# A change to a kernel

A Trainium2 kernel in Tile. Each change is traced through the code before it is run; then its result is given, and at the end why.

## The inputs

From the reference program:

~~~python
D_MODEL = 2048
BATCH = 1
SEQ = 256
DEPTH = 1
DEC_BATCH = 8
DEC_SEQ = 4
PAST_LEN = 2048
PAGE_SIZE = 128
D_A = D_MODEL // 2
D_B = D_MODEL
CONV_A_W = 3
CONV_B_W = 4
N_BLOCKS = 16
BLOCK = D_B // N_BLOCKS
C_LRU = 8.0
FFN_HIDDEN = -(-8 * D_MODEL // (3 * 256)) * 256
EPS = 1e-6
IN_COLS = 3 * D_A + 2 * D_B + 2 * D_MODEL
SPLITS = [D_A, 2 * D_A, 3 * D_A, 3 * D_A + D_B, 3 * D_A + 2 * D_B, 3 * D_A + 2 * D_B + D_MODEL]
kernel_name = "hybrid_conv_rglru_decoder_step"
_drawn_inputs = setup_inputs
def setup_inputs(seed: int = 0) -> dict:
    key = jax.random.key(seed)
    ks = jax.random.split(key, 24)
    nrm = lambda k, shape, s: jax.random.normal(k, shape, jnp.float32) * s
    u = jax.random.uniform(ks[10], (DEPTH, D_B), jnp.float32, 0.9, 0.999)
    p = u ** (1.0 / C_LRU)
    lam = jnp.log(p) - jnp.log1p(-p)
    return {
        "x_prompt": nrm(ks[0], (BATCH, SEQ, D_MODEL), 1.0),
        "x_sample": nrm(ks[1], (DEC_BATCH, DEC_SEQ, D_MODEL), 1.0),
        "state_conv_a": nrm(ks[2], (DEPTH, DEC_BATCH, CONV_A_W - 1, D_A), 1.0),
        "state_conv_b": nrm(ks[3], (DEPTH, DEC_BATCH, CONV_B_W - 1, D_B), 1.0),
        "state_lru_h": nrm(ks[4], (DEPTH, DEC_BATCH, D_B), 0.5),
        "w_in": nrm(ks[5], (DEPTH, D_MODEL, IN_COLS), D_MODEL ** -0.5),
        "conv_a_w": nrm(ks[6], (DEPTH, CONV_A_W, D_A), CONV_A_W ** -0.5),
        "w_out_a": nrm(ks[7], (DEPTH, D_A, D_MODEL), D_A ** -0.5),
        "conv_b_w": nrm(ks[8], (DEPTH, CONV_B_W, D_B), CONV_B_W ** -0.5),
        "conv_b_bias": nrm(ks[9], (DEPTH, D_B), 0.02),
        "w_r": nrm(ks[11], (DEPTH, N_BLOCKS, BLOCK, BLOCK), BLOCK ** -0.5),
        "b_r": nrm(ks[12], (DEPTH, D_B), 0.02),
        "w_i": nrm(ks[13], (DEPTH, N_BLOCKS, BLOCK, BLOCK), BLOCK ** -0.5),
        "b_i": nrm(ks[14], (DEPTH, D_B), 0.02),
        "lru_lambda": lam,
        "w_out_b": nrm(ks[15], (DEPTH, D_B, D_MODEL), D_B ** -0.5),
        "w_o": nrm(ks[16], (DEPTH, D_MODEL, D_MODEL), D_MODEL ** -0.5),
        "norm_pre_mix": 1.0 + nrm(ks[17], (DEPTH, D_MODEL), 0.02),
        "norm_post_mix": 1.0 + nrm(ks[18], (DEPTH, D_MODEL), 0.02),
        "norm_pre_ffn": 1.0 + nrm(ks[19], (DEPTH, D_MODEL), 0.02),
        "norm_post_ffn": 1.0 + nrm(ks[20], (DEPTH, D_MODEL), 0.02),
        "w_gate_up": nrm(ks[21], (DEPTH, D_MODEL, 2 * FFN_HIDDEN), D_MODEL ** -0.5),
        "w_down": nrm(ks[22], (DEPTH, FFN_HIDDEN, D_MODEL), FFN_HIDDEN ** -0.5),
    }
def setup_inputs(seed=0):
    import zlib
    import numpy as np
    out = dict(_drawn_inputs(seed))
    spreads = {}
    factors = {'b_r': 8.0,
     'b_i': 7.867,
     'norm_post_mix': 3.451,
     'norm_pre_ffn': 3.521,
     'norm_post_ffn': 4.974}
    for name, (base, spread) in spreads.items():
        noise = np.random.default_rng([zlib.crc32(name.encode()), seed]).standard_normal(out[name].shape)
        drawn = base * np.exp(spread * noise) if base else spread * noise
        out[name] = __import__('jax').numpy.asarray(drawn.astype(out[name].dtype))
    for name, factor in factors.items():
        out[name] = (out[name] * factor).astype(out[name].dtype)
    return out
~~~

## The kernel

This version passes the check below.

~~~python
from contextlib import ExitStack
import concourse.bass as bass
import concourse.tile as tile
from concourse import mybir
from concourse._compat import with_exitstack
F32 = mybir.dt.float32
F32R = mybir.dt.float32r
AF = mybir.ActivationFunctionType
ALU = mybir.AluOpType
P = 128
D_MODEL = 2048
SEQ = 256
NB = 8
NS = 4
T = SEQ + NB * NS
KD = D_MODEL // P
KA = KD // 2
DA = D_MODEL // 2
HID = 5632
KH = HID // P
C_LRU = 8.0
EPS = 1e-6
WARM = 16
NPAD = SEQ + 3 + NB * (NS + 3)
THIRDS = ((0, 16), (16, 32), (32, 44))
A_BG, A_CG, A_X = 0, KA, 2 * KA
B_X = 3 * KA
B_GATE = B_X + KD
GATE_A = B_GATE + KD
GATE_B = GATE_A + KD
ORDER = (("B", 0), ("A", 0), ("B", 1), ("A", 1), ("B", 2), ("A", 2), ("A", 3), ("B", 3))
RIDERS = {"bg_0": "r0", "ga0": "i0", "bg_1": "r1", "ga1": "i1", "bg_2": "r2", "ga2": "i2", "bg_3": "r3", "gb0": "i3"}
def plan():
    out = {}
    def add(name, w, k0, nk, ms, size=4, mmajor=0):
        ks = range(k0, k0 + nk - mmajor)
        order = [[(k, m) for k in ks[c:c + size] for m in range(4)] for c in range(0, len(ks), size)]
        last = [(k, m) for m in range(4) for k in range(k0 + nk - mmajor, k0 + nk)]
        order += [last[c:c + 4 * size] for c in range(0, len(last), 4 * size)]
        out[name] = (w, list(ms), order)
    def ri(name, q, half):
        out[name] = ("w_ri", range(4 * half, 4 * half + 4), [[(q, m) for m in range(4)]])
    for p in range(2):
        for nm, base in (("cg", A_CG), ("ax", A_X), ("bg", A_BG)):
            add(f"{nm}{p}", "w_in", 0, KD, range(base + 4 * p, base + 4 * p + 4), 2 if nm == "cg" and p == 0 else 4)
    for kind, n in ORDER:
        if kind == "A":
            add(f"ga{n}", "w_in", 0, KD, range(GATE_A + 4 * n, GATE_A + 4 * n + 4))
            add(f"ya{n}", "w_out_a", 0, KA, range(4 * n, 4 * n + 4))
        else:
            add(f"bx{n}", "w_in", 0, KD, range(B_X + 4 * n, B_X + 4 * n + 4))
            add(f"bg_{n}", "w_in", 0, KD, range(B_GATE + 4 * n, B_GATE + 4 * n + 4))
    for m in range(4):
        add(f"gb{m}", "w_in", 0, KD, range(GATE_B + 4 * m, GATE_B + 4 * m + 4))
    for m in range(4):
        add(f"yb{m}", "w_out_b", 0, KD, range(4 * m, 4 * m + 4))
    for m in range(4):
        add(f"wo{m}", "w_o", 0, KD, range(4 * m, 4 * m + 4), mmajor=8 if m == 3 else 0)
    for t, (h0, h1) in enumerate(THIRDS):
        for j in range(h0, h1, 2):
            add(f"gu{j}", "w_gate_up", 0, KD, (j, j + 1, KH + j, KH + j + 1))
        for m in range(4):
            add(f"dn{t}_{m}", "w_down", h0, h1 - h0, range(4 * m, 4 * m + 4), mmajor=12 if (t, m) == (2, 3) else 0)
    for q in range(4):
        ri(f"r{q}", q, 0)
        ri(f"i{q}", q, 1)
    return out
def stream():
    groups = plan()
    seq = []
    for name, (w, ms, chunks) in groups.items():
        if w == "w_ri":
            continue
        for c, chunk in enumerate(chunks):
            if c == len(chunks) - 1 and name in RIDERS:
                r = groups[RIDERS[name]]
                seq.append((r[0], r[1], r[2][0]))
            seq.append((w, ms, chunk))
    return seq
PV = {}
_n = 0
for _name, _w in (("g_pre", KD), ("g_pm", KD), ("g_pf", KD), ("g_po", KD), ("caw", 3 * KA), ("cbw", 4 * KD),
                  ("cbb", KD), ("br", KD), ("bi", KD), ("lam", KD), ("sta", KA * NB * 2), ("stb", KD * NB * 3),
                  ("h0", KD * NB)):
    PV[_name] = (_n, _w)
    _n += _w
NPV = _n
@with_exitstack
def hybrid_kernel(ctx: ExitStack, tc: tile.TileContext, xT, pv, wst, yT, na, nb, nh):
    nc = tc.nc
    cp = ctx.enter_context(tc.tile_pool(name="cp", bufs=1))
    wp = ctx.enter_context(tc.tile_pool(name="wp", bufs=3))
    qp = ctx.enter_context(tc.tile_pool(name="qp", bufs=1))
    tp = ctx.enter_context(tc.tile_pool(name="tp", bufs=2))
    ps = ctx.enter_context(tc.tile_pool(name="ps", bufs=4, space=bass.MemoryType.PSUM))
    NQ = 54
    cnt = [0]
    def q2(dt=F32):
        cnt[0] += 1
        return qp.tile([P, 2, T], dt, tag="q2", bufs=NQ, name=f"q{cnt[0]}")
    def bank(half):
        cnt[0] += 1
        return ps.tile([P, T], F32, tag=f"ps{half}", name=f"ps{cnt[0]}")
    pvt = cp.tile([P, NPV], F32, name="pvt")
    with tc.high_priority(offset=7000):
        nc.sync.dma_start(pvt[:, :4 * KD], pv[:, :4 * KD])
    def par(name, i, n=1):
        o = PV[name][0]
        return pvt[:, o + i:o + i + n]
    ones = cp.tile([P, P], F32, name="ones")
    nc.gpsimd.memset(ones, 1.0)
    epst = cp.tile([P, 1], F32, name="epst")
    nc.gpsimd.memset(epst, EPS)
    dummy = cp.tile([P, 1], F32, name="dummy")
    wz = cp.tile([P, T], mybir.dt.bfloat16, name="wz")
    nc.vector.memset(wz, 0.0)
    warm = ps.tile([P, T], F32, tag="ps1", name="warm")
    for i in range(WARM):
        nc.tensor.matmul(warm, wz[:, :P], wz, start=i == 0, stop=i == WARM - 1)
    groups = plan()
    riders = []
    off = [0]
    def prep(n):
        with tc.high_priority(offset=6000):
            raw = wp.tile([P, 2048], F32, tag="raw", bufs=3, name=f"raw{off[0]}")
            nc.sync.dma_start(raw[:, :n], wst[off[0]:off[0] + P * n].rearrange("(p n) -> p n", p=P))
            parts = []
            for c in range(0, n, 1024):
                w = min(1024, n - c)
                hi = wp.tile([P, 1024], F32R, tag="hi", bufs=4, name=f"hi{off[0]}_{c}")
                lo = wp.tile([P, 1024], F32R, tag="lo", bufs=4, name=f"lo{off[0]}_{c}")
                nc.scalar.copy(hi[:, :w], raw[:, c:c + w])
                nc.vector.tensor_tensor(out=lo[:, :w], in0=raw[:, c:c + w], in1=hi[:, :w].bitcast(F32),
                                        op=ALU.subtract)
                parts.append((hi, lo))
        off[0] += P * n
        return parts
    turn = [0]
    def product(name, act, half=None):
        _, ms, chunks = groups[name]
        if half is None:
            half = turn[0]
            turn[0] ^= 1
        banks = [bank(half) for _ in ms]
        total = sum(map(len, chunks))
        seen = {m: 0 for m in range(4)}
        for c, chunk in enumerate(chunks):
            if riders and riders[0][0] == (name, c):
                riders.pop(0)[1](half ^ 1)
            for k, _ in chunk:
                act(k)
            parts = prep(len(chunk) * P)
            runs = []
            for e, (k, m) in enumerate(chunk):
                if runs and runs[-1][0] == k:
                    runs[-1][1].append((m, e))
                else:
                    runs.append((k, [(m, e)]))
            for k, ents in runs:
                xh, xl = act(k)
                for n in range(3):
                    for m, e in ents:
                        w = parts[e // 8][n == 1][:, (e % 8) * P:(e % 8 + 1) * P]
                        nc.tensor.matmul(banks[m], w, xl if n == 2 else xh, start=seen[m] == 0,
                                         stop=seen[m] == 3 * total // 4 - 1)
                        seen[m] += 1
        return banks
    def block_diag(name, xs, half):
        banks = [bank(half) for _ in range(4)]
        (hi, lo), = prep(4 * P)
        for m in range(4):
            xh, xl = (t[:, m % 2] for t in xs[m // 2])
            for n in range(3):
                nc.tensor.matmul(banks[m], (lo if n == 1 else hi)[:, m * P:(m + 1) * P], xl if n == 2 else xh,
                                 start=n == 0, stop=n == 2)
        return banks
    def ride(host, chunk, fn):
        riders.append(((host, chunk), fn))
    def split1(hi, lo, src, scale):
        nc.scalar.activation(hi, src, AF.Copy, scale=scale)
        nc.vector.scalar_tensor_tensor(out=lo, in0=src, scalar=scale, in1=hi.bitcast(F32),
                                       op0=ALU.mult, op1=ALU.subtract)
    def split(src, scale=None):
        hi, lo = q2(F32R), q2(F32R)
        if scale is None:
            nc.scalar.copy(hi, src)
            nc.vector.tensor_tensor(out=lo, in0=src, in1=hi.bitcast(F32), op=ALU.subtract)
        else:
            for j in range(2):
                split1(hi[:, j], lo[:, j], src[:, j], scale[j])
        return hi, lo
    def pair(tiles):
        return lambda kt: (tiles[kt // 2][0][:, kt % 2], tiles[kt // 2][1][:, kt % 2])
    class Stats:
        def __init__(self, name):
            self.acc = tp.tile([P, T], F32, tag="acc", name=f"acc_{name}")
            self.name, self.n = name, 0
        def add(self, src, last=False):
            self.n += 1
            if self.n == 1:
                nc.scalar.activation(self.acc, src, AF.Square)
                return
            sq = tp.tile([P, T], F32, tag="sq", bufs=3, name=f"sq_{self.name}{self.n}")
            nc.scalar.activation(sq, src, AF.Square)
            if last:
                self.tail = sq
            else:
                nc.vector.tensor_tensor(out=self.acc, in0=self.acc, in1=sq, op=ALU.add)
        def rstd(self, half):
            pt = bank(half)
            nc.tensor.matmul(pt, ones, self.acc, start=True, stop=False)
            nc.tensor.matmul(pt, ones, self.tail, start=False, stop=True)
            r, w, t = (tp.tile([P, T], F32, tag=f"rstd{i}", bufs=2 if i == 0 else 1, name=f"rstd{i}_{self.name}")
                       for i in range(3))
            nc.scalar.activation(r, pt, AF.Abs_reciprocal_sqrt, scale=1.0 / D_MODEL, bias=epst)
            nc.vector.tensor_scalar(out=w, in0=pt, scalar1=-0.5 / D_MODEL, scalar2=-0.5 * EPS, op0=ALU.mult, op1=ALU.add)
            nc.vector.tensor_tensor(out=t, in0=w, in1=r, op=ALU.mult)
            nc.vector.tensor_tensor(out=t, in0=t, in1=r, op=ALU.mult)
            nc.vector.scalar_tensor_tensor(out=r, in0=t, scalar=1.5, in1=r, op0=ALU.add, op1=ALU.mult)
            return r
    def preload_rsqrt(after):
        nc.scalar.activation(dummy, after, AF.Abs_reciprocal_sqrt)
    def bc2(r):
        return r.unsqueeze(1).to_broadcast([P, 2, T])
    x, uraw = [], []
    st1 = Stats("x")
    def act_raw(kt):
        while len(x) <= kt // 2:
            k = len(x)
            with tc.high_priority(offset=6000):
                t = q2()
                nc.sync.dma_start(t, xT[:, 2 * k:2 * k + 2, :])
                x.append(t)
                uraw.append(split(t, [par("g_pre", 2 * k + j) for j in range(2)]))
            for j in range(2):
                st1.add(t[:, j], last=2 * k + j == KD - 1)
        return pair(uraw)(kt)
    nat = cp.tile([P, KA, 1 + NB, 2], F32, name="nat")
    nbt = cp.tile([P, KD, 1 + NB, 3], F32, name="nbt")
    nht = cp.tile([P, KD, 1 + NB], F32, name="nht")
    cs = cp.tile([P, KD], F32, name="cs")
    cs2 = cp.tile([P, KD], F32, name="cs2")
    def decay():
        lam = par("lam", 0, KD)
        def small(n):
            return cp.tile([P, KD], F32, name=n)
        ab, e, s, s2, acc, mx = (small(n) for n in ("ab", "le", "ls", "ls2", "lacc", "lmx"))
        nc.scalar.activation(ab, lam, AF.Abs)
        nc.scalar.activation(e, ab, AF.Exp, scale=-1.0)
        nc.vector.tensor_scalar(out=s, in0=e, scalar1=2.0, scalar2=None, op0=ALU.add)
        nc.vector.reciprocal(s, s)
        nc.vector.tensor_tensor(out=s, in0=s, in1=e, op=ALU.mult)
        nc.vector.tensor_tensor(out=s2, in0=s, in1=s, op=ALU.mult)
        nc.vector.tensor_scalar(out=acc, in0=s2, scalar1=1.0 / 19, scalar2=None, op0=ALU.mult)
        for d in range(17, 1, -2):
            nc.vector.scalar_tensor_tensor(out=acc, in0=acc, scalar=1.0 / d, in1=s2, op0=ALU.add, op1=ALU.mult)
        nc.vector.scalar_tensor_tensor(out=acc, in0=acc, scalar=1.0, in1=s, op0=ALU.add, op1=ALU.mult)
        nc.vector.tensor_scalar(out=mx, in0=lam, scalar1=-1.0, scalar2=0.0, op0=ALU.mult, op1=ALU.max)
        nc.vector.scalar_tensor_tensor(out=acc, in0=acc, scalar=2.0, in1=mx, op0=ALU.mult, op1=ALU.add)
        nc.vector.tensor_scalar(out=cs, in0=acc, scalar1=-C_LRU / 2, scalar2=None, op0=ALU.mult)
        nc.vector.tensor_scalar(out=cs2, in0=acc, scalar1=-C_LRU, scalar2=None, op0=ALU.mult)
    def seqs(ap):
        return ap.rearrange("p (b t) -> p b t", b=NB)
    class Padded:
        def __init__(self, w, name, state, new):
            self.w, self.name, self.new = w, name, new
            self.lp = SEQ + w - 1
            self.n = self.lp + NB * (NS + w - 1)
            self.t = tp.tile([P, NPAD], F32, tag="pad", bufs=4, name=f"pad_{name}")
            self.full = seqs(self.t[:, self.lp:self.n])
            self.prompt, self.sample = self.t[:, w - 1:self.lp], self.full[:, :, w - 1:]
            nc.gpsimd.memset(self.t[:, :w - 1], 0.0)
            nc.gpsimd.tensor_copy(self.full[:, :, :w - 1], seqs(state))
        def conv(self, out, taps, bias=None):
            w, lp, n = self.w, self.lp, self.n - self.w + 1
            nc.gpsimd.tensor_copy(self.new[:, 0, :], self.t[:, SEQ:lp])
            nc.gpsimd.tensor_copy(self.new[:, 1:, :], self.full[:, :, NS:])
            c = tp.tile([P, NPAD], F32, tag="cv", bufs=3, name=f"cv_{self.name}")
            if bias is None:
                nc.scalar.activation(c[:, :n], self.t[:, :n], AF.Copy, scale=taps[0])
            else:
                nc.scalar.activation(c[:, :n], self.t[:, :n], AF.Identity, scale=taps[0], bias=bias)
            for k in range(1, w - 1):
                nc.vector.scalar_tensor_tensor(out=c[:, :n], in0=self.t[:, k:k + n], scalar=taps[k], in1=c[:, :n],
                                               op0=ALU.mult, op1=ALU.add)
            nc.vector.scalar_tensor_tensor(out=out[:, :SEQ], in0=self.prompt, scalar=taps[-1], in1=c[:, :SEQ],
                                           op0=ALU.mult, op1=ALU.add)
            nc.vector.scalar_tensor_tensor(out=seqs(out[:, SEQ:]), in0=self.sample, scalar=taps[-1],
                                           in1=seqs(c[:, lp:self.n])[:, :, :NS], op0=ALU.mult, op1=ALU.add)
    u = []
    act_u = pair(u)
    ga = []
    rsq = []
    def first_norm(half):
        r = st1.rstd(half)
        for k in range(8):
            un = q2()
            nc.vector.tensor_tensor(out=un, in0=x[k], in1=bc2(r), op=ALU.mult)
            u.append(split(un, [par("g_pre", 2 * k + j) for j in range(2)]))
        nc.vector.tensor_tensor(out=r, in0=r, in1=r, op=ALU.mult)
        rsq.append(r)
    def rest_of_pv(half):
        nc.sync.dma_start(pvt[:, 4 * KD:], pv[:, 4 * KD:])
    ride("ax0", 0, rest_of_pv)
    ride("ax0", 2, first_norm)
    for p in range(2):
        cgb = product(f"cg{p}", act_raw if p == 0 else act_u)
        cg = [q2() for _ in range(2)]
        for j in range(4):
            nc.scalar.copy(cg[j // 2][:, j % 2], cgb[j])
        axb = product(f"ax{p}", act_raw if p == 0 else act_u)
        if p == 0:
            for j in range(2):
                nc.vector.tensor_tensor(out=cg[j], in0=cg[j], in1=bc2(rsq[0]), op=ALU.mult)
        cv = [q2() for _ in range(2)]
        for j in range(4):
            jj = 4 * p + j
            pad = Padded(3, f"a{jj}", par("sta", jj * NB * 2, NB * 2), nat[:, jj])
            c = cg[j // 2][:, j % 2]
            nc.vector.tensor_tensor(out=pad.prompt, in0=c[:, :SEQ], in1=axb[j][:, :SEQ], op=ALU.mult)
            nc.vector.tensor_tensor(out=pad.sample, in0=seqs(c[:, SEQ:]), in1=seqs(axb[j][:, SEQ:]), op=ALU.mult)
            pad.conv(cv[j // 2][:, j % 2], [par("caw", k * KA + jj) for k in range(3)])
        bgb = product(f"bg{p}", act_u)
        for j in range(4):
            c = cv[j // 2][:, j % 2]
            nc.vector.tensor_tensor(out=c, in0=c, in1=bgb[j], op=ALU.mult)
        for j in range(2):
            ga.append(split(cv[j]))
    nc.gpsimd.dma_start(na, nat)
    decay()
    m1 = []
    def gated_a(m):
        gb = product(f"ga{m}", act_u)
        sg = [q2() for _ in range(2)]
        for j in range(4):
            nc.scalar.activation(sg[j // 2][:, j % 2], gb[j], AF.Sigmoid)
        yb = product(f"ya{m}", pair(ga))
        for j in range(4):
            c = sg[j // 2][:, j % 2]
            nc.vector.tensor_tensor(out=c, in0=c, in1=yb[j], op=ALU.mult)
        m1.extend(sg)
    hb = []
    def conv_b(q, bxb):
        xb, xbs = [], []
        for h in range(2):
            xo = q2()
            for j in range(2):
                jj = 4 * q + 2 * h + j
                src = bxb[2 * h + j]
                pad = Padded(4, f"b{jj}", par("stb", jj * NB * 3, NB * 3), nbt[:, jj])
                nc.scalar.copy(pad.prompt, src[:, :SEQ])
                nc.scalar.copy(pad.sample, seqs(src[:, SEQ:]))
                pad.conv(xo[:, j], [par("cbw", k * KD + jj) for k in range(4)], par("cbb", jj))
            xb.append(xo)
            xbs.append(split(xo))
        return xb, xbs
    def gate(q, name, bias, xbs, half):
        pt = block_diag(f"{name}{q}", xbs, half)
        out = [q2() for _ in range(2)]
        for j in range(4):
            nc.scalar.activation(out[j // 2][:, j % 2], pt[j], AF.Sigmoid, bias=par(bias, 4 * q + j))
        return out
    def lru(q, xb, gl, rt, it):
        for h in range(2):
            r, i = rt[h], it[h]
            sq, e = q2(), q2()
            jj = 4 * q + 2 * h
            for j in range(2):
                nc.scalar.activation(e[:, j], r[:, j], AF.Exp, scale=cs2[:, jj + j:jj + j + 1])
                nc.scalar.activation(r[:, j], r[:, j], AF.Tanh, scale=cs[:, jj + j:jj + j + 1])
            nc.scalar.activation(sq, r, AF.Sqrt, scale=-4.0)
            nc.vector.tensor_scalar(out=e, in0=e, scalar1=0.5, scalar2=0.5, op0=ALU.mult, op1=ALU.add)
            nc.vector.tensor_scalar(out=r, in0=r, scalar1=-1.0, scalar2=1.0, op0=ALU.mult, op1=ALU.add)
            nc.vector.tensor_tensor(out=r, in0=r, in1=e, op=ALU.mult)
            nc.vector.tensor_scalar(out=r, in0=r, scalar1=-1.0, scalar2=2.0, op0=ALU.mult, op1=ALU.add)
            nc.vector.tensor_tensor(out=r, in0=r, in1=e, op=ALU.mult)
            nc.vector.tensor_tensor(out=sq, in0=sq, in1=r, op=ALU.mult)
            nc.vector.tensor_scalar(out=r, in0=r, scalar1=2.0, scalar2=-1.0, op0=ALU.mult, op1=ALU.add)
            nc.vector.tensor_tensor(out=i, in0=i, in1=xb[h], op=ALU.mult)
            nc.vector.tensor_tensor(out=i, in0=i, in1=sq, op=ALU.mult)
            h0 = par("h0", jj * NB, 2 * NB).rearrange("p (j b) -> p j b", j=2)
            t0 = tp.tile([P, 2, NB], F32, tag="t0", name=f"t0_{q}_{h}")
            nc.vector.tensor_tensor(out=t0, in0=r[:, :, SEQ:T:NS], in1=h0, op=ALU.mult)
            nc.vector.tensor_tensor(out=i[:, :, SEQ:T:NS], in0=i[:, :, SEQ:T:NS], in1=t0, op=ALU.add)
            nc.vector.memset(r[:, :, SEQ:T:NS], 0.0)
            nc.vector.memset(r[:, :, 0:1], 0.0)
            hs = sq
            nc.vector.tensor_tensor_scan(out=hs.rearrange("p j t -> p (j t)"), data0=r.rearrange("p j t -> p (j t)"),
                                         data1=i.rearrange("p j t -> p (j t)"), initial=0.0, op0=ALU.mult, op1=ALU.add)
            nc.gpsimd.tensor_copy(nht[:, jj:jj + 2, 0:1], hs[:, :, SEQ - 1:SEQ])
            nc.gpsimd.tensor_copy(nht[:, jj:jj + 2, 1:], hs[:, :, SEQ + NS - 1:T:NS])
            nc.vector.tensor_tensor(out=hs, in0=hs, in1=gl[h], op=ALU.mult)
            hb.append(split(hs))
    def quarter(q):
        xb, xbs = conv_b(q, product(f"bx{q}", act_u))
        rt, gl = [], [q2() for _ in range(2)]
        def r_part(half):
            rt.extend(gate(q, "r", "br", xbs, half))
        def i_part(half):
            lru(q, xb, gl, rt, gate(q, "i", "bi", xbs, half))
        ride(f"bg_{q}", 3, r_part)
        ride(f"ga{q}" if q < 3 else "gb0", 3, i_part)
        bgb = product(f"bg_{q}", act_u)
        for j in range(4):
            nc.scalar.activation(gl[j // 2][:, j % 2], bgb[j], AF.Gelu_apprx_tanh)
    for kind, n in ORDER:
        gated_a(n) if kind == "A" else quarter(n)
    sgb = []
    for m in range(4):
        gb = product(f"gb{m}", act_u)
        sg = [q2() for _ in range(2)]
        for j in range(4):
            nc.scalar.activation(sg[j // 2][:, j % 2], gb[j], AF.Sigmoid)
        sgb += sg
        if m == 0:
            nc.gpsimd.dma_start(nb, nbt)
            nc.gpsimd.dma_start(nh, nht)
    mg = []
    for m in range(4):
        yb = product(f"yb{m}", pair(hb))
        for j in range(4):
            c = sgb[2 * m + j // 2][:, j % 2]
            nc.vector.tensor_tensor(out=c, in0=c, in1=yb[j], op=ALU.mult)
        for j in range(2):
            c = sgb[2 * m + j]
            nc.vector.tensor_tensor(out=c, in0=c, in1=m1[2 * m + j], op=ALU.add)
            mg.append(split(c))
    x1 = []
    for k in range(8):
        t = q2()
        nc.gpsimd.dma_start(t, xT[:, 2 * k:2 * k + 2, :])
        x1.append(t)
    mx = [q2() for _ in range(8)]
    st = Stats("mix")
    for m in range(4):
        ob = product(f"wo{m}", pair(mg))
        for j in range(4):
            jj = 4 * m + j
            st.add(ob[j], last=jj == KD - 1)
            nc.scalar.activation(mx[jj // 2][:, jj % 2], ob[j], AF.Copy, scale=par("g_pm", jj))
        if m == 2:
            preload_rsqrt(mx[5][:, 1, 0:1])
    rstd2 = st.rstd(turn[0] ^ 1)
    st3 = Stats("x1")
    v = []
    for k in range(8):
        hi, lo = q2(F32R), q2(F32R)
        for js in ((0, 1), (1, 2)) if k < 2 else ((0, 2),):
            y, z = mx[k][:, js[0]:js[1]], x1[k][:, js[0]:js[1]]
            r = rstd2.unsqueeze(1).to_broadcast([P, js[1] - js[0], T])
            nc.vector.tensor_tensor(out=y, in0=y, in1=r, op=ALU.mult)
            nc.vector.tensor_tensor(out=z, in0=y, in1=z, op=ALU.add)
            for j in range(*js):
                split1(hi[:, j], lo[:, j], x1[k][:, j], par("g_pf", 2 * k + j))
        v.append((hi, lo))
    rstd3 = []
    ride("gu2", 1, lambda half: rstd3.append(st3.rstd(half)))
    f = [q2() for _ in range(8)]
    stf = Stats("f")
    for t, (h0, h1) in enumerate(THIRDS):
        hh = []
        def swiglu(g, up, sg, su):
            for j in range(2):
                nc.vector.tensor_tensor(out=g[:, j], in0=sg[j], in1=rstd3[0], op=ALU.mult)
                nc.vector.tensor_tensor(out=up[:, j], in0=su[j], in1=rstd3[0], op=ALU.mult)
            nc.scalar.activation(g, g, AF.Silu)
            nc.vector.tensor_tensor(out=g, in0=g, in1=up, op=ALU.mult)
            hh.append(split(g))
        for j0 in range(h0, h1, 2):
            gb = product(f"gu{j0}", pair(v))
            g, up = q2(), q2()
            if j0 == 0:
                for k in range(8):
                    for j in range(2):
                        st3.add(x1[k][:, j], last=2 * k + j == KD - 1)
                for j in range(2):
                    nc.scalar.copy(g[:, j], gb[j])
                    nc.scalar.copy(up[:, j], gb[2 + j])
                held = (g, up)
                continue
            if j0 == 2:
                swiglu(*held, [held[0][:, j] for j in range(2)], [held[1][:, j] for j in range(2)])
            swiglu(g, up, gb[:2], gb[2:])
        for m in range(4):
            db = product(f"dn{t}_{m}", lambda kt: pair(hh)(kt - h0))
            for j in range(4):
                jj = 4 * m + j
                fo = f[jj // 2][:, jj % 2]
                if t == 0:
                    nc.scalar.copy(fo, db[j])
                else:
                    nc.vector.tensor_tensor(out=fo, in0=fo, in1=db[j], op=ALU.add)
                if t == len(THIRDS) - 1:
                    stf.add(fo, last=jj == KD - 1)
                    nc.scalar.activation(fo, fo, AF.Copy, scale=par("g_po", jj))
            if (t, m) == (2, 2):
                preload_rsqrt(f[5][:, 1, 0:1])
    rstd4 = stf.rstd(turn[0] ^ 1)
    for k in range(8):
        nc.vector.tensor_tensor(out=f[k], in0=f[k], in1=bc2(rstd4), op=ALU.mult)
        nc.vector.tensor_tensor(out=f[k], in0=f[k], in1=x1[k], op=ALU.add)
        nc.sync.dma_start(yT[:, 2 * k:2 * k + 2, :], f[k])
def _rows(a):
    import numpy as np
    a = np.asarray(a)
    a = a.reshape(-1, a.shape[-1] // P, P)
    return a.transpose(2, 1, 0)
def _stream(ws):
    import numpy as np
    parts = []
    for name, ms, chunk in stream():
        w = ws[name]
        parts.append(np.stack([w[k, :, ms[m]] for k, m in chunk], axis=1).reshape(-1))
    return np.concatenate(parts)
def kernel(**inputs):
    import numpy as np
    import concourse.bacc as bacc
    from concourse.bass_utils import run_bass_kernel_spmd
    a = {k: np.asarray(v) for k, v in inputs.items()}
    ws = {}
    for name in ("w_in", "w_out_a", "w_out_b", "w_o", "w_gate_up", "w_down"):
        w = a[name][0]
        ws[name] = w.reshape(w.shape[0] // P, P, w.shape[1] // P, P)
    ri = np.stack([a["w_r"][0].reshape(4, 4, P, P), a["w_i"][0].reshape(4, 4, P, P)], axis=1)
    ws["w_ri"] = ri.reshape(4, 8, P, P).transpose(0, 2, 1, 3)
    xs = np.concatenate([a["x_prompt"].reshape(-1, D_MODEL), a["x_sample"].reshape(-1, D_MODEL)])
    pv = np.concatenate([
        _rows(a["norm_pre_mix"])[..., 0], _rows(a["norm_post_mix"])[..., 0], _rows(a["norm_pre_ffn"])[..., 0],
        _rows(a["norm_post_ffn"])[..., 0],
        _rows(a["conv_a_w"][0]).transpose(0, 2, 1).reshape(P, -1), _rows(a["conv_b_w"][0]).transpose(0, 2, 1).reshape(P, -1),
        _rows(a["conv_b_bias"])[..., 0], _rows(a["b_r"])[..., 0], _rows(a["b_i"])[..., 0], _rows(a["lru_lambda"])[..., 0],
        _rows(a["state_conv_a"][0]).reshape(P, -1), _rows(a["state_conv_b"][0]).reshape(P, -1),
        _rows(a["state_lru_h"][0]).reshape(P, -1)], axis=1)
    arrays = {"in_xT": np.ascontiguousarray(_rows(xs)), "in_pv": np.ascontiguousarray(pv), "in_wst": _stream(ws)}
    outs = {"out_yT": (P, KD, T), "out_na": (P, KA, 1 + NB, 2), "out_nb": (P, KD, 1 + NB, 3), "out_nh": (P, KD, 1 + NB)}
    nc = bacc.Bacc("TRN2", target_bir_lowering=False, num_devices=1)
    args = [nc.dram_tensor(n, v.shape, F32, kind="ExternalInput").ap() for n, v in arrays.items()]
    args += [nc.dram_tensor(n, s, F32, kind="ExternalOutput").ap() for n, s in outs.items()]
    with tile.TileContext(nc) as tc:
        hybrid_kernel(tc, *args)
    r = run_bass_kernel_spmd(nc, [arrays], core_ids=[0]).results[0]
    y = r["out_yT"].transpose(2, 1, 0).reshape(T, D_MODEL)
    na = r["out_na"].transpose(2, 3, 1, 0).reshape(1 + NB, 2, DA)
    nb = r["out_nb"].transpose(2, 3, 1, 0).reshape(1 + NB, 3, D_MODEL)
    nh = r["out_nh"].transpose(2, 1, 0).reshape(1 + NB, D_MODEL)
    return (y[:SEQ].reshape(1, SEQ, D_MODEL), y[SEQ:].reshape(NB, NS, D_MODEL),
            na[None, :1], nb[None, :1], nh[None, :1], na[None, 1:], nb[None, 1:], nh[None, 1:])
~~~

## The check

Each version is built for the chip and then run in the instruction-level simulator with its race detector on. The run must end, and the outputs must be finite and agree with the reference within bounds. A version can fail by a data race, a semaphore race, a deadlock, NaN or inf, wrong values, a read of memory that it has not written, or a refusal by the build. The simulator fills memory that was never written with NaN and refuses most reads of bytes that still belong to an earlier tile. Tile gives a tile its slot at its first write; tiles of one tag take their slots in the order in which the code first writes them, while other ready work may be reordered; a deadlock over slots is found when the kernel is built.

## Change 1, to the kernel above

~~~diff
--- before.py
+++ after.py
@@ -334,12 +334,17 @@
         sg = [q2() for _ in range(2)]
         for j in range(4):
             nc.scalar.activation(sg[j // 2][:, j % 2], gb[j], AF.Sigmoid)
+        if later:
+            later.pop(0)()
         yb = product(f"ya{m}", pair(ga))
         for j in range(4):
             c = sg[j // 2][:, j % 2]
             nc.vector.tensor_tensor(out=c, in0=c, in1=yb[j], op=ALU.mult)
         m1.extend(sg)
+        if later:
+            later.pop(0)()
     hb = []
+    later = []
     def conv_b(q, bxb):
         xb, xbs = [], []
         for h in range(2):
@@ -360,44 +365,44 @@
         for j in range(4):
             nc.scalar.activation(out[j // 2][:, j % 2], pt[j], AF.Sigmoid, bias=par(bias, 4 * q + j))
         return out
-    def lru(q, xb, gl, rt, it):
-        for h in range(2):
-            r, i = rt[h], it[h]
-            sq, e = q2(), q2()
-            jj = 4 * q + 2 * h
-            for j in range(2):
-                nc.scalar.activation(e[:, j], r[:, j], AF.Exp, scale=cs2[:, jj + j:jj + j + 1])
-                nc.scalar.activation(r[:, j], r[:, j], AF.Tanh, scale=cs[:, jj + j:jj + j + 1])
-            nc.scalar.activation(sq, r, AF.Sqrt, scale=-4.0)
-            nc.vector.tensor_scalar(out=e, in0=e, scalar1=0.5, scalar2=0.5, op0=ALU.mult, op1=ALU.add)
-            nc.vector.tensor_scalar(out=r, in0=r, scalar1=-1.0, scalar2=1.0, op0=ALU.mult, op1=ALU.add)
-            nc.vector.tensor_tensor(out=r, in0=r, in1=e, op=ALU.mult)
-            nc.vector.tensor_scalar(out=r, in0=r, scalar1=-1.0, scalar2=2.0, op0=ALU.mult, op1=ALU.add)
-            nc.vector.tensor_tensor(out=r, in0=r, in1=e, op=ALU.mult)
-            nc.vector.tensor_tensor(out=sq, in0=sq, in1=r, op=ALU.mult)
-            nc.vector.tensor_scalar(out=r, in0=r, scalar1=2.0, scalar2=-1.0, op0=ALU.mult, op1=ALU.add)
-            nc.vector.tensor_tensor(out=i, in0=i, in1=xb[h], op=ALU.mult)
-            nc.vector.tensor_tensor(out=i, in0=i, in1=sq, op=ALU.mult)
-            h0 = par("h0", jj * NB, 2 * NB).rearrange("p (j b) -> p j b", j=2)
-            t0 = tp.tile([P, 2, NB], F32, tag="t0", name=f"t0_{q}_{h}")
-            nc.vector.tensor_tensor(out=t0, in0=r[:, :, SEQ:T:NS], in1=h0, op=ALU.mult)
-            nc.vector.tensor_tensor(out=i[:, :, SEQ:T:NS], in0=i[:, :, SEQ:T:NS], in1=t0, op=ALU.add)
-            nc.vector.memset(r[:, :, SEQ:T:NS], 0.0)
-            nc.vector.memset(r[:, :, 0:1], 0.0)
-            hs = sq
-            nc.vector.tensor_tensor_scan(out=hs.rearrange("p j t -> p (j t)"), data0=r.rearrange("p j t -> p (j t)"),
-                                         data1=i.rearrange("p j t -> p (j t)"), initial=0.0, op0=ALU.mult, op1=ALU.add)
-            nc.gpsimd.tensor_copy(nht[:, jj:jj + 2, 0:1], hs[:, :, SEQ - 1:SEQ])
-            nc.gpsimd.tensor_copy(nht[:, jj:jj + 2, 1:], hs[:, :, SEQ + NS - 1:T:NS])
-            nc.vector.tensor_tensor(out=hs, in0=hs, in1=gl[h], op=ALU.mult)
-            hb.append(split(hs))
+    def lru(q, h, xb, gl, rt, it):
+        r, i = rt[h], it[h]
+        sq, e = q2(), q2()
+        jj = 4 * q + 2 * h
+        for j in range(2):
+            nc.scalar.activation(e[:, j], r[:, j], AF.Exp, scale=cs2[:, jj + j:jj + j + 1])
+            nc.scalar.activation(r[:, j], r[:, j], AF.Tanh, scale=cs[:, jj + j:jj + j + 1])
+        nc.scalar.activation(sq, r, AF.Sqrt, scale=-4.0)
+        nc.vector.tensor_scalar(out=e, in0=e, scalar1=0.5, scalar2=0.5, op0=ALU.mult, op1=ALU.add)
+        nc.vector.tensor_scalar(out=r, in0=r, scalar1=-1.0, scalar2=1.0, op0=ALU.mult, op1=ALU.add)
+        nc.vector.tensor_tensor(out=r, in0=r, in1=e, op=ALU.mult)
+        nc.vector.tensor_scalar(out=r, in0=r, scalar1=-1.0, scalar2=2.0, op0=ALU.mult, op1=ALU.add)
+        nc.vector.tensor_tensor(out=r, in0=r, in1=e, op=ALU.mult)
+        nc.vector.tensor_tensor(out=sq, in0=sq, in1=r, op=ALU.mult)
+        nc.vector.tensor_scalar(out=r, in0=r, scalar1=2.0, scalar2=-1.0, op0=ALU.mult, op1=ALU.add)
+        nc.vector.tensor_tensor(out=i, in0=i, in1=xb[h], op=ALU.mult)
+        nc.vector.tensor_tensor(out=i, in0=i, in1=sq, op=ALU.mult)
+        h0 = par("h0", jj * NB, 2 * NB).rearrange("p (j b) -> p j b", j=2)
+        t0 = tp.tile([P, 2, NB], F32, tag="t0", name=f"t0_{q}_{h}")
+        nc.vector.tensor_tensor(out=t0, in0=r[:, :, SEQ:T:NS], in1=h0, op=ALU.mult)
+        nc.vector.tensor_tensor(out=i[:, :, SEQ:T:NS], in0=i[:, :, SEQ:T:NS], in1=t0, op=ALU.add)
+        nc.vector.memset(r[:, :, SEQ:T:NS], 0.0)
+        nc.vector.memset(r[:, :, 0:1], 0.0)
+        hs = sq
+        nc.vector.tensor_tensor_scan(out=hs.rearrange("p j t -> p (j t)"), data0=r.rearrange("p j t -> p (j t)"),
+                                     data1=i.rearrange("p j t -> p (j t)"), initial=0.0, op0=ALU.mult, op1=ALU.add)
+        nc.gpsimd.tensor_copy(nht[:, jj:jj + 2, 0:1], hs[:, :, SEQ - 1:SEQ])
+        nc.gpsimd.tensor_copy(nht[:, jj:jj + 2, 1:], hs[:, :, SEQ + NS - 1:T:NS])
+        nc.vector.tensor_tensor(out=hs, in0=hs, in1=gl[h], op=ALU.mult)
+        hb.append(split(hs))
     def quarter(q):
         xb, xbs = conv_b(q, product(f"bx{q}", act_u))
         rt, gl = [], [q2() for _ in range(2)]
         def r_part(half):
             rt.extend(gate(q, "r", "br", xbs, half))
         def i_part(half):
-            lru(q, xb, gl, rt, gate(q, "i", "bi", xbs, half))
+            it = gate(q, "i", "bi", xbs, half)
+            later.extend(lambda h=h: lru(q, h, xb, gl, rt, it) for h in range(2))
         ride(f"bg_{q}", 3, r_part)
         ride(f"ga{q}" if q < 3 else "gb0", 3, i_part)
         bgb = product(f"bg_{q}", act_u)
@@ -411,6 +416,8 @@
         sg = [q2() for _ in range(2)]
         for j in range(4):
             nc.scalar.activation(sg[j // 2][:, j % 2], gb[j], AF.Sigmoid)
+        if later:
+            later.pop(0)()
         sgb += sg
         if m == 0:
             nc.gpsimd.dma_start(nb, nbt)
~~~

### Trace

1. Hunks in order.
 - `gated_a`: after the sigmoids of `ga{m}`, `if later: later.pop(0)()`; a second pop after `m1.extend(sg)`. Whatever callable is queued then emits its instructions there.
 - `later = []` is added beside `hb = []`.
 - `lru(q, xb, ...)` becomes `lru(q, h, xb, ...)`, handling one half. It touches tag `q2` (`sq`, `e`, the split pair), tag `t0`, the tile `nht` and the list `hb`.
 - `i_part`: the gate `it` is computed as before, while the two `lru` calls are queued in `later` instead of being run.
 - The `gb{m}` loop: one pop after the sigmoids, before `sgb += sg` and before the `if m == 0` block that stores `nb` and `nh`.

2. Names and closures. Does `gated_a` use `later` before it is bound? `gated_a` is defined earlier, but it is first called in `for kind, n in ORDER`, after `later = []`. The lambda fixes `h` with `h=h`; `q`, `xb`, `gl` and `rt` belong to one call of `quarter`, and `it` to one call of `i_part`. `rt` was filled by `r_part` at `bg_{q}` chunk 3. Each queued call therefore sees its own quarter's tiles. `gl` is written by the Gelu activations after `product(f"bg_{q}", ...)`, and `i_part` is invoked only in the next host product. The names hold.

3. Queue by hand. `ORDER` is B0, A0, B1, A1, B2, A2, A3, B3.
 - B0: `i_part` of q=0 is booked on ("ga0", 3). A0: `product("ga0")` runs it at chunk 3, so `later` has 2 entries. The first pop after the sigmoids runs h=0; the second, after `ya0`, runs h=1. `later` is empty.
 - A1 and A2 do the same for q=1 and q=2.
 - A3: nothing was booked on `ga3` (q=3 uses `gb0`), so both tests find an empty list.
 - B3: `i_part` is booked on ("gb0", 3). In the last loop with m=0, `product("gb0")` queues both halves; one pop runs h=0. With m=1 the pop runs h=1. At m=2 and m=3 the list is empty.
 The list drains before the `yb` loop, and `hb` is filled in order q, h, giving 8 entries for `pair(hb)`. The order of `hb` is right.

4. Slots of `q2`, `NQ = 54`. Does a longer life of `rt`, `it`, `xb`, `gl` exceed it? Take A2: `u` is 16, `ga` 8, `m1` 4, `hb` 8, giving 36. Quarter 2 adds `xb` 2, `xbs` 4, `gl` 2, `rt` 2, `it` 2, giving 48. Once the i gate's matmuls have read `xbs`, 44 remain. `sg` makes 46; in h=0 `sq`, `e` and the split pair make 50. Then `rt[0]`, `it[0]`, `xb[0]`, `gl[0]`, `sq` and `e` end: 44. For h=1 the peak is 48, ending at 42.
 At gb0: `u` 16, `m1` 8, `hb` 12 make 36; with quarter 3 it is 48, then 44 without `xbs`, 46 with `sg`, and 50 in h=0, then 44. In m=1: 46, then 50, then 44. gb2 and gb3 bring 48. All counts are within 54, and no allocation needs a slot whose release comes later in the code. The slot question closes on these sums.

5. PSUM. Do the postponed calls hold banks? `lru` names no PSUM tile; `gate` still reads its four banks with the sigmoids within `i_part`, right after `block_diag`. The rider uses `half ^ 1` as before. Tags `ps0` and `ps1` keep four buffers each, and their order of first writes is unchanged. No bank changes hands differently.

6. Stream order. `prep` walks `off`, and `_stream` follows `stream()`. `lru` calls no `prep`, while the `prep` of `block_diag` stays at the rider's place. The weight offsets agree.

7. Engines. `lru` has the same instructions with the same operands, now per half. The GpSimd copies `nc.gpsimd.tensor_copy(nht[...], hs[...])` are SBUF to SBUF, which the Trainium skill's GPSIMD page allows, PSUM being what that engine cannot reach. `t0` keeps two slots and each use ends before the next call. Nothing new is illegal.

8. Who writes `nht`, and when is it read? The only writers are the two copies in `lru`: `nht[:, jj:jj + 2, 0:1]` and `nht[:, jj:jj + 2, 1:]`, with `jj = 4 * q + 2 * h`. Rows 0 to 1 come from q=0, h=0, and so on; rows 12 and 13 from q=3, h=0; rows 14 and 15 from q=3, h=1. There is no memset of `nht`, whose tile in `cp` is [P, 16, 9] with its own name.
 The only reader is `nc.gpsimd.dma_start(nh, nht)`, inside `if m == 0` of the gb loop, and it takes all 16 rows. Before the change, both halves of q=3 ran inside `product("gb0")` at chunk 3, hence before that line. After the change, step 3 gives this order in m=0: product gb0 (queue), sigmoids, pop of h=0 (rows 12, 13), `sgb += sg`, `dma_start(nb, nbt)`, `dma_start(nh, nht)`. The pop of h=1 follows in m=1, after `product("gb1")`.

9. Could Tile delay the DMA until the rows 14 and 15 are written? Dependencies are drawn from the access history in code order. At the DMA, the history of those rows holds no write. The copies of h=1 come later as writers, so they must wait for the DMA's read to end. The order is thus fixed the wrong way round: it is neither a race nor a matter of schedule. Rows 14 and 15, 18 floats on each of 128 partitions, are read without ever having been written. No other tile of `cp` shares that space, and it holds the simulator's NaN fill.

10. `nbt` for the other store. `nbt[:, jj]` is written through `self.new` in `Padded.conv`, called by `conv_b` during `quarter(3)` for jj 12 to 15, ahead of the gb loop. That store stays complete.

11. Weighing. Slots, banks, closures and weight stream close. The store of `nh` is certain on every schedule to read two rows of `nht` before their first write; left alone, the fill would arrive in `out_nh` as NaN. The forecast is a failure at this DMA, as a read of memory never written, with NaN in the output as its consequence and the next likeliest report.

Verdict before the run: it reads memory that it has not written, or goes out of bounds (chance of passing: 2 in 100).

### Result

The version read memory that it had not written, or went out of bounds.

~~~text
RuntimeError: Attempt to read data for sbuf tensor nht_99 (id: 14) accessed memory that's partially uninitialized
~~~

## Trying a fix

Steps 8 and 9 found this fault: the message's `nht` is the tile that `dma_start(nh, nht)` reads at m == 0, before the h=1 pop at m == 1. A repair must put both stores after that pop; moving `nh` alone suffices.

~~~diff
--- before.py
+++ after.py
@@ -422,4 +422,5 @@
         if m == 0:
             nc.gpsimd.dma_start(nb, nbt)
+        if m == 1:
             nc.gpsimd.dma_start(nh, nht)
     mg = []
~~~

At m == 1 the pop of h=1 comes before the moved line, so rows 14 and 15 have their writes in the history and the DMA waits for both GpSimd copies. The store of `nb` keeps its place. No tile or slot is added; the `q2` sums peak at 50 of 54. The remaining risk is a second fault hidden behind the first, such as a slot order that those sums missed, and it looks small. Chance of passing: 94 in 100.

The patched version passed the check.

The run confirms that `nh` is stored after its last writes, and it bears out the forecast; the patched version was not run on a chip. The patch cures the fault and keeps the queue of halves; it only moves the `nh` store one trip later in the code. No second place needs mending. The text before the patch says "A repair must put both stores after that pop"; that is false, since `nbt` is complete before the loop and its store rightly stays at m == 0.

## Why change 1 failed

The rule that decides the case is one of code order: in straight code like this, Tile by itself draws a read's wait only to a write that stands before the read, so a read placed ahead of the tile's only write of those bytes takes bytes that were never written for that tile (here, bytes that nobody wrote). The same `if m == 0` was safe in the passing kernel because `lru` ran both halves inside `product("gb0")`. On a chip (not run) the last two rows of `out_nh` would carry whatever SBUF held, so the fault is real.

The trace in hindsight. The forecast was right, in the kind of failure and in the tile. Step 8 decided it by listing the writers of `nht` against the store, and step 9 rightly found that later writers can only wait for it. Step 10's check of `nbt` also holds, and the patched version passed with that store left in place. Recounting gives the slots of step 4 again (a peak of 50 of 54 in A2, at gb0 and at gb1). The trace named no second fault, and the slot and closure checks fit the pass.

To carry over. When work is moved into a queue that is drained one entry per trip, find every read of the tiles this work writes, and count whether each entry that writes the bytes read is popped before that read.
